# A change to a kernel

A Trainium2 kernel in raw Bass. Each change is traced through the code before it is run; then its result is given, and at the end why.

## The inputs

From the reference program:

~~~python
D_MODEL = 1024
BATCH = 1
SEQ = 256
DEPTH = 2
D_FF = 2816
A_HEADS = 8
A_KV_HEADS = 2
A_HEAD_DIM = 64
WINDOW = 128
A_BLOCK = 128
B_HEADS = 4
B_KEY_DIM = 128
B_VAL_DIM = 128
B_CHUNK = 64
C_HEADS = 16
C_Q_RANK = 256
C_KV_RANK = 256
C_NOPE = 64
C_ROPE = 32
C_V = 64
C_QBLOCK = 128
ROPE_THETA = 10000.0
LN_EPS = 1e-5
RMS_EPS = 1e-6
DEEPNORM_ALPHA = (2 * DEPTH) ** 0.25
DEEPNORM_BETA = (8 * DEPTH) ** -0.25
N_EVEN = (DEPTH + 1) // 2
N_ODD = DEPTH // 2
N_SUB = 3
A_Q_W = A_HEADS * A_HEAD_DIM
A_KV_W = A_KV_HEADS * A_HEAD_DIM
B_K_W = B_HEADS * B_KEY_DIM
B_V_W = B_HEADS * B_VAL_DIM
HYB_SPLITS = (A_Q_W, A_KV_W, A_KV_W, B_K_W, B_K_W, B_K_W, B_V_W, B_V_W)
HYB_IN = sum(HYB_SPLITS)
HYB_OUT = A_Q_W + B_V_W
MLA_DOWN = C_Q_RANK + C_KV_RANK + C_ROPE
F32 = jnp.float32
kernel_name = 'hybrid_swa_hgrn2_mla_macaron_deepnorm_adaln'
_drawn_inputs = setup_inputs
def setup_inputs(seed: int = 0) -> dict:
    key = jax.random.key(seed)
    ks = jax.random.split(key, 24)
    nrm = lambda k, shape, s: jax.random.normal(k, shape, F32) * s
    d = D_MODEL
    return {
        'x': nrm(ks[0], (BATCH, SEQ, d), 1.0),
        'c': nrm(ks[1], (BATCH, d), 1.0),
        'positions': jnp.broadcast_to(jnp.arange(SEQ, dtype=jnp.int32), (BATCH, SEQ)),
        'ada_w': nrm(ks[2], (DEPTH, d, N_SUB * 3 * d), 0.1 * d ** -0.5),
        'ada_b': nrm(ks[3], (DEPTH, N_SUB * 3 * d), 0.01),
        'ln_g': 1.0 + nrm(ks[4], (DEPTH, N_SUB, d), 0.01),
        'ln_b': nrm(ks[5], (DEPTH, N_SUB, d), 0.01),
        'ffn_w_gate': nrm(ks[6], (DEPTH, 2, d, D_FF), d ** -0.5),
        'ffn_w_up': nrm(ks[7], (DEPTH, 2, d, D_FF), d ** -0.5),
        'ffn_w_down': nrm(ks[8], (DEPTH, 2, D_FF, d), DEEPNORM_BETA * D_FF ** -0.5),
        'hyb_w_in': nrm(ks[9], (N_EVEN, d, HYB_IN), d ** -0.5),
        'hyb_w_out': nrm(ks[10], (N_EVEN, HYB_OUT, d), DEEPNORM_BETA * HYB_OUT ** -0.5),
        'attn_sink': nrm(ks[11], (N_EVEN, A_HEADS), 0.5),
        'hgrn_lb_logits': nrm(ks[12], (DEPTH + 1, B_K_W), 0.1),
        'hgrn_norm_w': 1.0 + nrm(ks[13], (N_EVEN, B_HEADS, B_VAL_DIM), 0.01),
        'mla_w_down': nrm(ks[14], (N_ODD, d, MLA_DOWN), d ** -0.5),
        'mla_q_norm': 1.0 + nrm(ks[15], (N_ODD, C_Q_RANK), 0.01),
        'mla_kv_norm': 1.0 + nrm(ks[16], (N_ODD, C_KV_RANK), 0.01),
        'mla_w_uq': nrm(ks[17], (N_ODD, C_Q_RANK, C_HEADS * (C_NOPE + C_ROPE)), C_Q_RANK ** -0.5),
        'mla_w_ukv': nrm(ks[18], (N_ODD, C_KV_RANK, C_HEADS * (C_NOPE + C_V)), C_KV_RANK ** -0.5),
        'mla_w_out': nrm(ks[19], (N_ODD, C_HEADS * C_V, d), DEEPNORM_BETA * (C_HEADS * C_V) ** -0.5),
    }
def setup_inputs(seed=0):
    import zlib
    import numpy as np
    out = dict(_drawn_inputs(seed))
    spreads = {}
    factors = {'ada_b': 6.899,
     'attn_sink': 8.0,
     'hgrn_lb_logits': 8.0,
     'hgrn_norm_w': 8.0,
     'mla_q_norm': 8.0,
     'mla_kv_norm': 8.0}
    for name, (base, spread) in spreads.items():
        noise = np.random.default_rng([zlib.crc32(name.encode()), seed]).standard_normal(out[name].shape)
        drawn = base * np.exp(spread * noise) if base else spread * noise
        out[name] = jnp.asarray(drawn.astype(out[name].dtype))
    for name, factor in factors.items():
        out[name] = (out[name] * factor).astype(out[name].dtype)
    return out
~~~

## The kernel

This version passes the check below. Parts that the changes do not touch are left out, as marked.

~~~python
import math
from contextlib import ExitStack
import numpy as np
import concourse.bass as bass
from concourse import mybir
F32 = mybir.dt.float32
F32R = mybir.dt.float32r
I32 = mybir.dt.int32
ALU = mybir.AluOpType
ACT = mybir.ActivationFunctionType
AX = mybir.AxisListType
P = 128
D = 1024
SEQ = 256
DFF = 2816
KD = D // P
NT = SEQ // P
# ... lines 18 to 28 left out
ADA_RING = 4
ADA_W = 1024
PIECES = KD * 3
def build(nc, A, out):
    subs = [("ffn", 0, 0), ("hyb", 0, 0), ("ffn", 0, 1), ("ffn", 1, 0), ("mla", 1, 0), ("ffn", 1, 1)]
    last_sub = len(subs) - 1
    n_slots = {"ffn": 3 * NCH, "hyb": 17, "mla": 15}
    base = [0]
    for kind, _, _ in subs:
        base.append(base[-1] + n_slots[kind])
    ALL_SLOTS = base[-1]
    ffn_units = [2 * NCH * sum(k == "ffn" for k, _, _ in subs[:s]) for s in range(len(subs) + 1)]
    with ExitStack() as ctx:
        def sb(name, shape, dt=F32):
            return ctx.enter_context(nc.sbuf_tensor(name, shape, dt))
        def sem(name):
            return ctx.enter_context(nc.semaphore(name))
# ... lines 46 to 48 left out
        x = sb("x", [P, NT, D])
        hT_hi = sb("hT_hi", [P, KD, SEQ], F32R)
        hT_lo = sb("hT_lo", [P, KD, SEQ], F32R)
        gate_row = sb("gate_row", [P, 3, D])
        fT_hi = sb("fT_hi", [P, NT, CW], F32R)
        fT_lo = sb("fT_lo", [P, NT, CW], F32R)
        arena = sb("arena", [P, 11264])
        ident = sb("ident", [P, P])
        ones = sb("ones", [P, P])
        cond = sb("cond", [P, 2, KD])
        ln_nat = sb("ln_nat", [96, P])
        ln_col = sb("ln_col", [P, 96])
        mod_G = sb("mod_G", [P, 6, KD])
        mod_B = sb("mod_B", [P, 6, KD])
        mod_1s = sb("mod_1s", [P, KD])
        stats = sb("stats", [P, 2, 6])
        mean_var = sb("mean_var", [P, 2])
        var_eps = sb("var_eps", [P, 1])
        rstd = sb("rstd", [P, 1])
# ... lines 68 to 73 stand in the diff
        ln_rows = arena[:, 8192:10240].rearrange("p (v n) -> p v n", v=2)
        spare_row = gate_row[:, 0, :]
        o_win = spare_row.rearrange("p (t n) -> p t n", t=NT)
        hf = arena[:, 0:2048].rearrange("p (d t n) -> p d t n", d=2, t=NT)
# ... lines 78 to 125 left out
        banks = [ctx.enter_context(nc.psum_tensor(f"bank{i}", [P, 512], F32)) for i in range(8)]
        Y = [[banks[0], banks[1]], [banks[2], banks[3]]]
        G = [banks[4], banks[5]]
        T = [banks[6], banks[7]]
        raw_full = [sem(f"raw_full{i}") for i in range(RAW)]
        hi_ready = sem("hi_ready")
        lo_ready = [sem(f"lo_ready{i}") for i in range(RING)]
        slot_used = sem("slot_used")
        ada_full = [sem(f"ada_full{i}") for i in range(ADA_RING)]
        acc_init = sem("acc_init")
# ... lines 136 to 142 stand in the diff
        ln_col_ready = sem("ln_col_ready")
        ada_cols = sem("ada_cols")
        ada_gate = sem("ada_gate")
        mods_ready = sem("mods_ready")
        gate_ready = sem("gate_ready")
# ... lines 148 to 162 left out
        h_ready = sem("h_ready")
# ... lines 164 to 225 left out
        ada = A["ada_w"].rearrange("l (p k) n -> l p k n", k=KD)
        ada_plan = {}
        for s, (kind, _, _) in enumerate(subs):
# ... lines 229 to 243 left out
        def hybrid_plan():
# ... lines 245 to 247 left out
            for n, piece in enumerate(pieces):
# ... lines 249 to 266 left out
        def mla_plan():
            yield from (("enter", 0), ("c", (0, 0)), ("enter", 1), ("c", (0, 1)), ("kr", (0, 0)), ("kr", (0, 1)),
# ... lines 269 to 293 left out
        def slot_size(j):
            for s, (kind, _, _) in enumerate(subs):
# ... lines 296 to 303 left out
            return 2 * m + jj if m < 2 else (4 + m - 2 if jj == 0 else None)
        def dS_before(m):
            return (0, 2, 4, 5)[m]
# ... lines 307 to 312 stand in the diff
            def __call__(self, ins):
                ins.then_inc(self.s, 1)
                self.n += 1
# ... lines 316 to 326 left out
        def _(sp):
            def load(j0, i, parts):
                if not (isinstance(i, int)) or j0 >= RAW:
                    j = j0 - RAW
                    sp.wait_ge(lo_ready[j % RING], j // RING + 1 + i)
                for dst, src in parts(w_raw[:, j0 % RAW, :]):
                    sp.dma_start(dst, src).then_inc(raw_full[j0 % RAW], 16)
            def block(w, rows, cols, width):
                def parts(raw):
                    k = (rows[1] - rows[0]) // P
                    v = raw[:, 0:k * width].rearrange("p (k n) -> p k n", k=k)
                    for h in range(2):
                        yield (v[:, h * k // 2:(h + 1) * k // 2, :],
                               w[rows[0] + h * k // 2 * P:rows[0] + (h + 1) * k // 2 * P, cols:cols + width]
                               .rearrange("(k p) n -> p k n", p=P))
                return parts
            def ffn_slot(l, half, kind, c):
                def parts(raw):
                    if kind < 2:
                        v = raw.rearrange("p (k n) -> p k n", k=4)
                        for n, w in enumerate((A["ffn_w_gate"], A["ffn_w_up"])):
                            yield (v[:, :, n * CW:(n + 1) * CW],
                                   w[l, half, kind * 512:kind * 512 + 512, bass.ds(c * CW, CW)]
                                   .rearrange("(k p) n -> p k n", p=P))
                    else:
                        for q in range(2):
# ... lines 353 to 359 stand in the diff
                        for q in range(3):
                            load(base[s] + 3 * c0 + q, i, ffn_slot(l, half, q, c0 + 2 * i))
                    ffn_walk(sp, s, body)
                if kind == "mla":
                    with nc.allow_non_contiguous_dma(reason="few words"):
                        sp.wait_ge(diff_ready, 2)
                        sp.dma_start(pos_col[:, :], A["positions"][0].rearrange("(t p) -> p t", p=P)).then_inc(mla_in, 16)
                        for v, w in enumerate((A["mla_q_norm"], A["mla_kv_norm"])):
                            sp.dma_start(norm_col[:, 2 * v:2 * v + 2], w[0].rearrange("(k p) -> p k", p=P))\
                                .then_inc(mla_in, 16)
                    for n in range(2):
                        load(base[s] + n, 0, block(A["mla_w_down"][0], (n * 512, n * 512 + 512), 0, 512))
                    load(base[s] + 2, 0, block(A["mla_w_down"][0], (0, D), 512, 32))
                    for g in range(4):
                        load(base[s] + 3 + 2 * g, 0, block(A["mla_w_uq"][0], (0, 256), g * 384, 384))
                        load(base[s] + 4 + 2 * g, 0, block(A["mla_w_ukv"][0], (0, 256), g * 512, 512))
                    for n in range(4):
                        load(base[s] + MOUT + n, 0, block(A["mla_w_out"][0], (n * 256, n * 256 + 256), 0, D))
                if kind == "hyb":
                    win = A["hyb_w_in"][0]
                    def mixer_inputs():
                        sp.wait_ge(x_ready, 2 * s)
                        sp.dma_start(lb_logits, A["hgrn_lb_logits"].rearrange("(o a) n -> o a n", o=1)
                                     .broadcast_to([P, 3, 512])).then_inc(mix_in, 16)
                        sp.dma_start(pos_row, A["positions"].broadcast_to([P, SEQ])).then_inc(mix_in, 16)
                        with nc.allow_non_contiguous_dma(reason="256 words"):
                            sp.dma_start(pos_col[:, :], A["positions"][0].rearrange("(t p) -> p t", p=P))\
                                .then_inc(mix_in, 16)
                        sp.dma_start(sink_cols[:, :], A["attn_sink"].broadcast_to([P, 8])).then_inc(mix_in, 16)
                        sp.dma_start(norm_row, A["hgrn_norm_w"].rearrange("o h n -> o (h n)").broadcast_to([P, 512]))\
                            .then_inc(mix_in, 16)
                    for g, (c0, width) in enumerate(HG):
                        for n in range(width * KD // SLOT):
                            rows = (n * 512, n * 512 + 512) if width == 512 else (0, D)
# ... lines 394 to 396 left out
                    for n in range(4):
                        load(base[s] + HOUT + n, 0, block(A["hyb_w_out"][0], (n * 256, n * 256 + 256), 0, D))
            for t in range(NT):
                sp.wait_ge(x_ready, 2 * last_sub + t + 1)
                sp.dma_start(out[0, t * P:(t + 1) * P, :], x[:, t, :]).then_inc(out_done, 16)
            sp.wait_ge(out_done, 32)
# ... lines 403 to 412 stand in the diff
                if a >= ADA_RING:
                    pool.wait_ge(acc_step, a - ADA_RING + 1 + 12 * i)
                k, v = divmod(n0, 3)
                pool.dma_start(ada_raw[:, a % ADA_RING, :],
# ... lines 417 to 435 stand in the diff
                                    base=0, pattern=[[-1, P]], channel_multiplier=1).then_inc(ident_ready, 1)
# ... lines 437 to 444 stand in the diff
                    pool.wait_ge(ho_done, 8)
                elif subs[s][0] == "mla":
                    pool.wait_ge(o_ready, O0 + 4)
                for v, w in enumerate((A["ln_g"], A["ln_b"])):
                    pool.dma_start(ln_rows[:, v, :], w[l, sub:sub + 1, :].broadcast_to([P, D]))\
                        .then_inc(ln_rows_in, 16)
                for t in range(NT):
# ... lines 452 to 458 left out
                    step(nc.gpsimd.tensor_tensor(x[:, t, :], x[:, t, :], ln_rows[:, 0, :], ALU.mult))
                    step.wait()
                    nc.gpsimd.tensor_tensor(x[:, t, :], x[:, t, :], ln_rows[:, 1, :], ALU.add).then_inc(x_ready, 1)
                pool.wait_ge(x_ready, 2 * (s + 1))
            for s, (kind, _, _) in enumerate(subs):
                if kind == "ffn":
                    for loop, nxt in enumerate(ada_plan[s]):
                        acc_start(nxt)
                        if loop == 0:
                            pool.wait_ge(h_ready, 2 * s + 2)
                        with pool.Fori(0, 2) as i:
                            for n in range(12):
                                ada_piece(nxt, n, i)
                if kind == "hyb":
# ... lines 473 to 492 left out
                    for j in range(2):
                        for d in range(2):
                            blk = tri[64 * j + 32 * d:64 * j + 32 * d + 32, d, 1, 64 * j:64 * j + 64]
                            step(nc.gpsimd.tensor_scalar(blk, blk, -1.0, None, ALU.add))
# ... lines 497 to 543 left out
                if kind == "mla":
# ... lines 545 to 548 left out
                    def rotate(x, t, done, outs):
# ... lines 550 to 555 left out
                        for out in outs:
                            nc.gpsimd.tensor_tensor(out[:, :, 0:16], rp[:, 0, 0:h, :], rp[:, 1, 0:h, :], ALU.subtract)
                            op = nc.gpsimd.tensor_tensor(out[:, :, 16:32], rp[:, 2, 0:h, :], rp[:, 3, 0:h, :], ALU.add)
# ... lines 559 to 584 left out
        def _(act):
            def split_hi(j0, i):
                if isinstance(i, int) and j0 >= ALL_SLOTS:
                    return
                act.wait_ge(raw_full[j0 % RAW], 32 * (j0 // RAW + 1 + RING // RAW * i))
                if j0 >= RING:
                    act.wait_ge(slot_used, j0 - RING + 1 + RING * i)
                n = slot_size(j0)
                nc.scalar.activation(w_hi[:, j0 % RING, 0:n], w_raw[:, j0 % RAW, 0:n], ACT.Copy).then_inc(hi_ready, 1)
            def enter(s, tiles):
                for t in tiles:
                    u = 2 * s + t
                    act.wait_ge(n_tr, 2 * u + 1)
                    if t == 0:
                        act.wait_ge(mods_ready, s + 1)
                    if u > 0:
                        act.wait_ge(h_ready, u)
                    for k in range(4):
                        mm = nc.scalar.activation(scratch[:, k * P:(k + 1) * P], G[t][:, k * P:(k + 1) * P],
                                                  ACT.Identity, bias=mod_B[:, s, k:k + 1], scale=mod_G[:, s, k:k + 1])
                    mm.then_inc(hf_act, 1)
                    act.wait_ge(hf_act, u + 1)
                    act.wait_ge(hf_dve, u + 1)
                    nc.scalar.activation(hT_hi[:, :, t * P:(t + 1) * P],
                                         scratch.rearrange("p (k n) -> p k n", k=KD), ACT.Copy).then_inc(h_hi_ready, 1)
            def attention_exp(m):
                act.wait_ge(s_max, m + 1)
                if m >= 4:
                    act.wait_ge(o_att, m - 3)
                for a in range(2):
                    op = nc.scalar.activation(win_s[:, m % 2, a, :], win_s[:, m % 2, a, :], ACT.Exp,
                                              bias=neg_max[:, m % 2, a:a + 1], accum_out=den[:, m % 4, a:a + 1])
# ... lines 617 to 634 stand in the diff
                        u = ffn_units[s] + 2 * c0 + 4 * i
                        nxt = base[s] + 3 * (c0 + 1)
                        fin = None if loop is not None else fin_of(s, c0)
                        for t in range(NT):
                            act.wait_ge(gu_done, u + t + 1)
                            nc.scalar.activation(sg[:, t, :], G[t][:, 0:CW], ACT.Silu).then_inc(silu_done, 1)
                            if t == 1 and fin is not None:
                                gate_half(fin, 0, T[0])
                            if t == 0 or c0 < NCH - 1:
                                split_hi(nxt + 2 * t, i)
                            act.wait_ge(hid_tr, u + t + 1)
                            nc.scalar.activation(fT_hi[:, t, :], T[t][:, 0:CW], ACT.Copy).then_inc(fT_hi_ready, 1)
                            if t == 0:
# ... lines 648 to 653 stand in the diff
                        if stage == "enter":
                            enter(s, (m,))
                            if m == 1:
# ... lines 657 to 708 left out
                        elif stage == "owin":
                            for half in range(2):
                                bank = banks[(6, 7, 2, 3)[2 * m + half]]
                                act.wait_ge(o_tr, O0 + 2 * m + half + 1)
                                nc.scalar.activation(hT_hi[:, 4 * half:4 * half + 4, m * P:(m + 1) * P],
                                                     bank[:, :].rearrange("p (k n) -> p k n", k=4), ACT.Copy)\
# ... lines 715 to 717 left out
                if kind == "hyb":
                    for stage, m in hybrid_plan():
# ... lines 720 to 752 left out
                        elif stage == "qk":
                            act.wait_ge(lb_done, 1)
                            for n in range(2):
                                act.wait_ge(qk_tr, n + 1)
                                nc.scalar.activation(qT[:, 2 * n:2 * n + 2, :], G[n][:, :], ACT.Copy).then_inc(qk_act, 1)
# ... lines 758 to 764 left out
                        elif stage == "owin":
                            if m == 0:
                                for n in range(3):
                                    split_hi(base[s] + 16 + n, 0)
# ... lines 769 to 780 left out
                        elif stage == "turn":
                            for n, (e, src, scale) in enumerate(((0, 4, 1.0), (1, 4, -1.0), (2, 5, 1.0), (3, 6, 1.0))):
# ... lines 783 to 801 left out
                        elif stage == "out" and m == (0, 1):
                            split_hi(base[s] + 19, 0)
        @block.vector
        def _(dve):
            step = Count(dve, dve_step)
            def split_lo(j0, i):
                if isinstance(i, int) and j0 >= ALL_SLOTS:
                    return
                dve.wait_ge(hi_ready, j0 + 1 + RING * i)
                n = slot_size(j0)
                nc.vector.tensor_tensor(w_lo[:, j0 % RING, 0:n], w_raw[:, j0 % RAW, 0:n],
                                        w_hi[:, j0 % RING, 0:n].bitcast(F32), ALU.subtract)\
                    .then_inc(lo_ready[j0 % RING], 1)
# ... lines 815 to 823 stand in the diff
                                               scalar=cond[:, 1, bass.ds(k + 4 * i, 1)], in1=acc[:, v * D:(v + 1) * D],
                                               op0=ALU.mult, op1=ALU.add).then_inc(acc_step, 1)
            def enter(s, tiles):
                for t in tiles:
                    u = 2 * s + t
                    dve.wait_ge(n_tr, 2 * u + 2)
                    if u > 0:
                        dve.wait_ge(h_ready, u)
                    if t == 0:
                        dve.wait_ge(mods_ready, s + 1)
                    for k in range(4, 8):
                        op = nc.vector.tensor_scalar(scratch[:, k * P:(k + 1) * P], T[t][:, (k - 4) * P:(k - 3) * P],
                                                     mod_G[:, s, k:k + 1], mod_B[:, s, k:k + 1], ALU.mult, ALU.add)
                    op.then_inc(hf_dve, 1)
                    dve.wait_ge(h_hi_ready, u + 1)
                    nc.vector.tensor_tensor(hT_lo[:, :, t * P:(t + 1) * P],
                                            scratch.rearrange("p (k n) -> p k n", k=KD),
                                            hT_hi[:, :, t * P:(t + 1) * P].bitcast(F32), ALU.subtract)\
                        .then_inc(h_ready, 1)
            def mods(s, bank):
                dve.wait_ge(ada_cols, s + 1)
                if s == 0:
                    nc.vector.tensor_scalar(mod_G[:, 0, :], bank[:, 8:16], 1.0, None, ALU.add)
                    nc.vector.tensor_copy(mod_B[:, 0, :], bank[:, 0:8]).then_inc(mods_ready, 1)
                    return
                step(nc.vector.tensor_scalar(mod_1s[:, :], bank[:, 8:16], 1.0, None, ALU.add))
                step.wait()
                g, b = ln_col[:, (s - 1) * 8:s * 8], ln_col[:, 48 + (s - 1) * 8:48 + s * 8]
                nc.vector.tensor_tensor(mod_G[:, s, :], mod_1s[:, :], g, ALU.mult)
                step(nc.vector.tensor_tensor(mod_B[:, s, :], mod_1s[:, :], b, ALU.mult))
                step.wait()
                nc.vector.tensor_tensor(mod_B[:, s, :], mod_B[:, s, :], bank[:, 0:8], ALU.add).then_inc(mods_ready, 1)
            def norm(s, t):
# ... lines 857 to 863 stand in the diff
                for half in range(2):
                    c = slice(half * 512, half * 512 + 512)
                    step(nc.vector.tensor_tensor(scratch[:, c], Y[t][half][:, :], gate_row[:, s % 3, c], ALU.mult))
                for half in range(2):
                    c = slice(half * 512, half * 512 + 512)
                    dve.wait_ge(dve_step, step.n - 1)
                    step(nc.vector.scalar_tensor_tensor(out=x[:, t, c], in0=x[:, t, c], scalar=ALPHA,
                                                        in1=scratch[:, c], op0=ALU.mult, op1=ALU.add))
                for half in range(2):
                    c = slice(half * 512, half * 512 + 512)
                    dve.wait_ge(dve_step, step.n - 1)
                    step(nc.vector.bn_stats(stats[:, half, :], x[:, t, c]))
# ... lines 876 to 878 left out
                nc.vector.tensor_scalar(var_eps[:, :], mean_var[:, 1:2], LN_EPS, None, ALU.add).then_inc(var_ready, 1)
                dve.wait_ge(rstd_ready, u + 1)
                nc.vector.tensor_scalar(x[:, t, :], x[:, t, :], mean_var[:, 0:1], rstd[:, 0:1],
                                        ALU.subtract, ALU.mult).then_inc(n_ready, 1)
            def hybrid(s):
                for stage, m in hybrid_plan():
                    if stage == "enter":
                        if m == 1:
                            enter(s, (1,))
                            split_lo(base[s] + 2, 0)
                    elif stage == "lb":
# ... lines 890 to 898 left out
                        step(nc.vector.tensor_tensor(lb_tmp, lb_logits[:, 0, :], lb_logits[:, 1, :], ALU.add))
                        step.wait()
                        step(nc.vector.tensor_tensor(lb_tmp, lb_tmp, lb_logits[:, 2, :], ALU.add))
# ... lines 902 to 904 left out
                        step(nc.vector.tensor_tensor(lb_rows[:, 0, :], lb_logits[:, 0, :], lb_tmp, ALU.mult))
                        step.wait()
                        nc.vector.tensor_scalar(lb_rows[:, 1, :], lb_rows[:, 0, :], -1.0, 1.0, ALU.mult, ALU.add)\
                            .then_inc(lb_done, 1)
                    elif stage == "proj":
                        if 2 * m[0] + m[1] >= 1:
                            split_lo(base[s] + 2 * m[0] + m[1] + 2, 0)
# ... lines 912 to 916 left out
                    elif stage == "S":
                        t, p = divmod(m, 4)
# ... lines 919 to 994 left out
                    elif stage == "hnorm":
# ... lines 996 to 999 left out
                        nc.vector.tensor_scalar(ssq[:, 4 * m:4 * m + 4], ssq[:, 4 * m:4 * m + 4], 1.0 / P, RMS_EPS,
                                                ALU.mult, ALU.add).then_inc(ms_ready, 1)
# ... lines 1002 to 1012 left out
            def mla(s):
                for stage, m in mla_plan():
# ... lines 1015 to 1044 left out
                    elif stage == "c":
                        t = m[1]
                        dve.wait_ge(sq_ready, R0 + t + 1)
                        c2 = slice(2 * t, 2 * t + 2)
                        step(nc.vector.tensor_reduce(ssq[:, c2], c_tmp[:, t, :].rearrange("p (v n) -> p v n", v=2),
                                                     AX.X, ALU.add))
                        step.wait()
                        nc.vector.tensor_scalar(ssq[:, c2], ssq[:, c2], 1.0 / 256, RMS_EPS, ALU.mult, ALU.add)\
                            .then_inc(ms_ready, 1)
                        dve.wait_ge(rms_ready, R0 + t + 1)
                        for v in range(2):
                            c = slice(v * 256, v * 256 + 256)
                            op = nc.vector.tensor_scalar(c_nat[:, t, c], banks[t][:, c], rms[:, 2 * t + v:2 * t + v + 1],
                                                         None, ALU.mult)
# ... lines 1059 to 1069 left out
                    elif stage == "qkT":
                        for t in range(NT):
                            for n, dst in enumerate((mqT, mkT)):
                                bank = banks[(6, 7, 0, 1)[2 * t + n]]
                                dve.wait_ge(qk4_tr, 2 * m + t + 1)
                                nc.vector.tensor_copy(dst[:, m % 2, :, t * P:(t + 1) * P],
                                                      bank[0:96, :].rearrange("p (h n) -> p h n", h=4))\
# ... lines 1077 to 1093 left out
                    elif stage == "owin":
                        for half in range(2):
                            out_lo(O0 + 2 * m + half, 4 * half, banks[(6, 7, 2, 3)[2 * m + half]], m)
                    for n in mla_split(stage, m):
                        split_lo(base[s] + n, 0)
            def out_lo(n, k0, bank, t):
                dve.wait_ge(o_hi, n + 1)
                hi = hT_hi[:, k0:k0 + 4, t * P:(t + 1) * P]
# ... lines 1102 to 1122 stand in the diff
                        u = ffn_units[s] + 2 * c0 + 4 * i
                        nxt = base[s] + 3 * (c0 + 1)
                        for t in range(NT):
                            dve.wait_ge(silu_done, u + t + 1)
                            nc.vector.tensor_tensor(hid[:, t, :], sg[:, t, :], G[t][:, CW:2 * CW], ALU.mult)\
                                .then_inc(hid_ready, 1)
                            if loop is not None and loop < len(plan):
                                for n in range((0, 2)[t], (2, 4)[t]):
                                    ada_piece(plan[loop], 6 * ((c0 - 1) % 5) + n, i)
                            if t == 0 or c0 < NCH - 1:
                                split_lo(nxt + 2 * t, i)
# ... lines 1134 to 1139 stand in the diff
                                    mods(fin_of(s, c0), T[1])
                            if loop is not None and loop < len(plan) and t == 1:
                                for n in range(4, 6):
                                    ada_piece(plan[loop], 6 * ((c0 - 1) % 5) + n, i)
# ... lines 1144 to 1148 left out
                norm(s, 0)
                if s < last_sub:
                    enter(s + 1, (0,))
                norm(s, 1)
# ... lines 1153 to 1167 stand in the diff
                if s > 0:
                    pe.wait_ge(n_ready, 2 * (s - 1) + t + 1)
                for k in range(KD):
                    bank = (G, T)[k // 4][t]
                    mm = nc.tensor.transpose(bank[:, (k % 4) * P:(k % 4 + 1) * P], x[:, t, k * P:(k + 1) * P],
                                             ident[:, :])
                    if k % 4 == 3:
                        mm.then_inc(n_tr, 1)
# ... lines 1176 to 1183 left out
            def out_project(s, n, t, slots, inputs):
# ... lines 1185 to 1189 left out
                for q in range(2):
                    for half in range(2):
                        k, w = 2 * n + q, slice(q * D + half * 512, q * D + half * 512 + 512)
                        tok = slice(t * P, (t + 1) * P)
                        mm = product(Y[t][half][:, :], hT_hi[:, k, tok], hT_lo[:, k, tok], w_hi[:, j0 % RING, w],
                                     w_lo[:, j0 % RING, w], k == 0, k == KD - 1)
# ... lines 1196 to 1202 left out
            def mla(s):
                for stage, m in mla_plan():
                    if stage == "enter":
                        enter(s, m)
                    elif stage in M_SLOT:
                        g, t = m
                        piece = mla_piece(stage, m)
                        width, tiles = {"c": (512, KD), "kr": (32, KD), "uq": (384, 2), "ukv": (512, 2)}[stage]
                        k0 = 2 if stage == "ukv" else 0
                        bank = banks[t + (2 if stage == "kr" else 0)]
                        if stage == "c":
                            pe.wait_ge(h_ready, 2 * s + t + 1)
# ... lines 1215 to 1243 left out
                    elif stage == "qkT":
# ... lines 1245 to 1247 left out
                        for t in range(NT):
                            if t == 0 and m > 0:
                                pe.wait_ge(qk4_ready, 4 * m)
                            for n, src in enumerate((q_nat, k_nat)):
                                bank = banks[(6, 7, 0, 1)[2 * t + n]]
# ... lines 1253 to 1300 left out
            def hybrid(s):
                for stage, m in hybrid_plan():
                    if stage == "enter":
                        enter(s, m)
                    elif stage == "proj":
                        g, t = m
                        width = HG[g][1]
                        if g == 0:
                            pe.wait_ge(h_ready, 2 * s + t + 1)
# ... lines 1310 to 1396 left out
                    elif stage == "turn":
                        for n, e in enumerate((0, 1, 2)):
# ... lines 1399 to 1409 left out
                        for j in range(2):
                            for h in range(4):
                                c = slice(h * P + 64 * j, h * P + 64 * j + 64)
# ... lines 1413 to 1415 left out
                    elif stage == "chain":
# ... lines 1417 to 1419 left out
                        for jj in range(2):
                            j = jj if d == 0 else 1 - jj
                            rows = slice(64 * j, 64 * j + 64)
                            first = m < 2 and jj == 0
                            if dS_index(m, jj) is not None:
                                if dS_index(m, jj) > 0:
                                    pe.wait_ge(S_ready, dS_index(m, jj))
                                for h in range(4):
                                    c = slice(h * P, (h + 1) * P)
# ... lines 1429 to 1433 left out
                            for h in range(4):
                                c = slice(h * P, (h + 1) * P)
# ... lines 1436 to 1444 left out
                        for k in range(4):
                            mm = nc.tensor.transpose(banks[4 + m][:, k * P:(k + 1) * P], hq[:, m, k * P:(k + 1) * P],
                                                     ident[:, :])
                        mm.then_inc(o_tr, 1)
# ... lines 1449 to 1463 stand in the diff
                    def up(t, c0, i, ks):
                        u = ffn_units[s] + 2 * c0 + 4 * i + t
                        for k in ks:
                            j0 = base[s] + 3 * c0 + k // 4
                            if k == 0:
                                if c0 == 0 and isinstance(i, int):
                                    pe.wait_ge(h_ready, 2 * s + t + 1)
# ... lines 1471 to 1474 left out
                            w = slice((k % 4) * 512, (k % 4 + 1) * 512)
                            tok = slice(t * P, (t + 1) * P)
                            mm = product(G[t][:, :], hT_hi[:, k, tok], hT_lo[:, k, tok],
                                         w_hi[:, j0 % RING, w], w_lo[:, j0 % RING, w], k == 0, k == KD - 1)
                            if k == 3 and t == 1:
                                mm.then_inc(slot_used, 1)
                        if ks[-1] == KD - 1:
                            mm.then_inc(gu_done, 1)
                    def turn(t, c0, i, frees_slot=False):
                        pe.wait_ge(hid_ready, ffn_units[s] + 2 * c0 + 4 * i + t + 1)
                        for q in range(2):
                            mm = nc.tensor.transpose(T[t][:, q * P:(q + 1) * P], hid[:, t, q * P:(q + 1) * P],
# ... lines 1487 to 1490 left out
                    def down(t, c0, i, frees_slot=False):
# ... lines 1492 to 1495 left out
                        for half in range(2):
                            for q in range(2):
                                w = slice(q * D + half * 512, q * D + half * 512 + 512)
                                mm = product(Y[t][half][:, :], fT_hi[:, t, q * P:(q + 1) * P],
                                             fT_lo[:, t, q * P:(q + 1) * P], w_hi[:, j0 % RING, w],
                                             w_lo[:, j0 % RING, w], c0 == 0 and q == 0, c0 == NCH - 1 and q == 1,
                                             slot_used if frees_slot and half == 0 and q == 0 else None)
# ... lines 1503 to 1509 left out
                    def body(c0, i, loop):
                        fin = None if loop is not None else fin_of(s, c0)
                        if fin is not None:
                            ada_cols_of(fin, T[1])
                        turn(0, c0, i)
                        if fin is not None:
                            ada_gate_of(fin, 1, G[0])
                        if c0 < NCH - 1:
                            up(1, c0, i, range(KD))
                            down(0, c0, i, frees_slot=True)
                            if fin is not None:
                                ada_gate_of(fin, 0, T[0])
# ... lines 1522 to 1530 stand in the diff
                            if fin is not None:
                                ada_gate_of(fin, 0, T[0])
                                pe.wait_ge(mods_ready, fin + 1)
                            up(1, c0, i, range(4, KD))
# ... lines 1535 to 1542 stand in the diff
                if kind == "hyb":
                    hybrid(s)
                if kind == "mla":
                    mla(s)
_INS = ["x", "c", "positions", "ada_w", "ada_b", "ln_g", "ln_b", "ffn_w_gate", "ffn_w_up", "ffn_w_down",
        "hyb_w_in", "hyb_w_out", "attn_sink", "hgrn_lb_logits", "hgrn_norm_w", "mla_w_down", "mla_q_norm",
        "mla_kv_norm", "mla_w_uq", "mla_w_ukv", "mla_w_out"]
def kernel(**inputs):
# ... lines 1551 to 1560 left out
    out = nc.dram_tensor("out_0_dram", (1, SEQ, D), F32, kind="ExternalOutput").ap()
# ... lines 1562 to 1564 left out
~~~

## The check

Each version is built for the chip and then run in the instruction-level simulator with its race detector on. The run must end, and the outputs must be finite and agree with the reference within bounds. A version can fail by a data race, a semaphore race, a deadlock, NaN or inf, wrong values, a read of memory that it has not written, or a refusal by the build. The simulator fills memory that was never written with NaN and refuses most reads of bytes that still belong to an earlier tile.

## Change 1, to the kernel above

~~~diff
--- before.py
+++ after.py
@@ -68,6 +68,7 @@
         neg_half = sb("neg_half", [P, 1])
         ada_raw = arena[:, 0:4096].rearrange("p (r n) -> p r n", r=ADA_RING)
         scratch = arena[:, 3072:4096]
+        acc_gate0 = arena[:, 10240:11264]
         acc = arena[:, 4096:7168]
         sg = arena[:, 7168:7680].rearrange("p (t n) -> p t n", t=NT)
         hid = arena[:, 7680:8192].rearrange("p (t n) -> p t n", t=NT)
@@ -136,7 +137,11 @@
         acc_bias = sem("acc_bias")
         acc_step = sem("acc_step")
         consts_in = sem("consts_in")
-        x_in = sem("x_in")
+        cond_in = sem("cond_in")
+        first_full = [sem(f"first_full{i}") for i in range(ADA_RING)]
+        first_bias = sem("first_bias")
+        gate_bias = sem("gate_bias")
+        x_in = [sem(f"x_in{t}") for t in range(NT)]
         ident_ready = sem("ident_ready")
         cond_ready = sem("cond_ready")
         ln_col_tr = sem("ln_col_tr")
@@ -307,6 +312,12 @@
         def S_last(m, jj):
             return {(0, 1): 1, (1, 1): 3, (2, 0): 2, (3, 0): 4}[m, jj]
         HSTEP = [(0, 0), (1, 1), (0, 1), (1, 0)]
+        FIRST = 2 * KD
+        def first_piece(a):
+            v, k = divmod(a, KD)
+            return k, slice(v * D, (v + 1) * D), acc[:, v * D:(v + 1) * D] if v < 2 else acc_gate0
+        def gate_base(s):
+            return (2, 0)[s] if s < 2 else 2 * s
         class Count:
             def __init__(self, eng, s):
                 self.eng, self.s, self.n = eng, s, 0
@@ -353,7 +364,12 @@
                             yield (raw[:, q * D:(q + 1) * D],
                                    A["ffn_w_down"][l, half, bass.ds(c * CW + q * P, P), :])
                 return parts
-            sp.wait_ge(acc_step, PIECES - 8)
+            sp.dma_start(cond[:, 0, :], A["c"][0].rearrange("(p k) -> p k", k=KD)).then_inc(cond_in, 16)
+            for a in range(FIRST):
+                if a >= ADA_RING:
+                    sp.wait_ge(acc_step, a - ADA_RING + 1)
+                k, cols, _ = first_piece(a)
+                sp.dma_start(ada_raw[:, a % ADA_RING, :], ada[0, :, k, cols]).then_inc(first_full[a % ADA_RING], 16)
             for s, (kind, l, half) in enumerate(subs):
                 if kind == "ffn":
                     def body(c0, i, loop):
@@ -403,10 +419,6 @@
         @block.gpsimd
         def _(pool):
             step = Count(pool, pool_step)
-            pool.dma_start(cond[:, 0, :], A["c"][0].rearrange("(p k) -> p k", k=KD)).then_inc(consts_in, 16)
-            for v, w in enumerate((A["ln_g"], A["ln_b"])):
-                pool.dma_start(ln_nat[48 * v:48 * v + 48, :],
-                               w.rearrange("l s (j p) -> (l s j) p", p=P)).then_inc(consts_in, 16)
             def ada_piece(s, n0, i):
                 l, sub = divmod(s, N_SUB)
                 a = s * PIECES + n0
@@ -417,19 +429,15 @@
                                ada[l, :, k + 4 * i, sub * 3 * D + v * D:sub * 3 * D + (v + 1) * D])\
                     .then_inc(ada_full[a % ADA_RING], 16)
             def acc_start(s):
-                n = s
-                if n > 0:
-                    pool.wait_ge(ada_gate, 2 * n)
+                if s == 1:
+                    pool.wait_ge(ada_cols, 1)
+                else:
+                    pool.wait_ge(ada_gate, gate_base(s))
                 nc.gpsimd.memset(acc, 0.0).then_inc(acc_init, 1)
-                pool.wait_ge(acc_init, n + 1)
+                pool.wait_ge(acc_init, s + 1)
                 l, sub = divmod(s, N_SUB)
                 pool.dma_start(acc[0:1, :], A["ada_b"][l:l + 1, sub * 3 * D:(sub + 1) * 3 * D])\
                     .then_inc(acc_bias, 16)
-            acc_start(0)
-            for n in range(ADA_RING):
-                ada_piece(0, n, 0)
-            for t in range(NT):
-                pool.dma_start(x[:, t, :], A["x"][0, t * P:(t + 1) * P, :]).then_inc(x_in, 16)
             step(nc.gpsimd.memset(ident[:, :], 0.0))
             step.wait()
             nc.gpsimd.affine_select(out=ident[:, :], in_=ident[:, :], compare_op=ALU.not_equal, fill=1.0,
@@ -437,8 +445,15 @@
             nc.gpsimd.memset(ones[:, :], 1.0).then_inc(ident_ready, 1)
             nc.gpsimd.memset(neg_half[:, :], -0.5).then_inc(ident_ready, 1)
             pool.wait_ge(ident_ready, 3)
-            for n in range(ADA_RING, PIECES):
-                ada_piece(0, n, 0)
+            for v, w in enumerate((A["ln_g"], A["ln_b"])):
+                pool.dma_start(ln_nat[48 * v:48 * v + 48, :],
+                               w.rearrange("l s (j p) -> (l s j) p", p=P)).then_inc(consts_in, 16)
+            pool.dma_start(x[:, 1, :], A["x"][0, P:2 * P, :]).then_inc(x_in[1], 16)
+            pool.wait_ge(acc_step, FIRST)
+            for a in range(FIRST, PIECES):
+                pool.wait_ge(acc_step, a - ADA_RING + 1)
+                k, cols, _ = first_piece(a)
+                pool.dma_start(ada_raw[:, a % ADA_RING, :], ada[0, :, k, cols]).then_inc(ada_full[a % ADA_RING], 16)
             def ln_tail(s):
                 l, sub = divmod(s, N_SUB)
                 if subs[s][0] == "hyb":
@@ -617,18 +632,22 @@
                 op.then_inc(s_exp, 1)
             def gate_half(s, half, bank):
                 w = 0.5 if subs[s][0] == "ffn" else 1.0
-                act.wait_ge(ada_gate, 2 * s + 2 - half)
+                act.wait_ge(ada_gate, gate_base(s) + 2 - half)
                 nc.scalar.activation(gate_row[:, s % 3, half * 512:half * 512 + 512], bank[:, :], ACT.Copy,
                                      bias=w, scale=w).then_inc(gate_ready, 1)
-            act.wait_ge(consts_in, 48)
+            act.dma_start(x[:, 0, :], A["x"][0, 0:P, :]).then_inc(x_in[0], 16)
+            act.wait_ge(acc_init, 1)
+            act.dma_start(acc[0:1, 0:2 * D], A["ada_b"][0:1, 0:2 * D]).then_inc(first_bias, 16)
+            act.dma_start(acc_gate0[0:1, :], A["ada_b"][0:1, 2 * D:3 * D]).then_inc(gate_bias, 16)
+            act.wait_ge(cond_in, 16)
             nc.scalar.activation(cond[:, 1, :], cond[:, 0, :], ACT.Silu).then_inc(cond_ready, 1)
-            gate_half(0, 1, G[0])
-            gate_half(0, 0, T[0])
-            for j in range(3):
-                split_hi(j, 0)
+            split_hi(0, 0)
             for s, (kind, _, _) in enumerate(subs):
                 if kind == "ffn":
-                    enter(s, range(NT))
+                    for t in range(NT):
+                        enter(s, (t,))
+                        if s == 0:
+                            split_hi(t + 1, 0)
                     if s > 0 and subs[s - 1][0] == "ffn":
                         split_hi(base[s] + 2, 0)
                     def body(c0, i, loop):
@@ -648,6 +667,9 @@
                                 if fin is not None:
                                     gate_half(fin, 1, G[0])
                                 split_hi(nxt + 1, i)
+                            elif fin == 1:
+                                gate_half(0, 1, G[1])
+                                gate_half(0, 0, G[1])
                     ffn_walk(act, s, body)
                 if kind == "mla":
                     for stage, m in mla_plan():
@@ -815,9 +837,9 @@
             def ada_piece(s, n0, i):
                 a = s * PIECES + n0
                 k, v = divmod(n0, 3)
-                dve.wait_ge(ada_full[a % ADA_RING], 16 * (a // ADA_RING + 1 + 3 * i))
+                dve.wait_ge(ada_full[a % ADA_RING], 16 * ((a - FIRST) // ADA_RING + 1 + 3 * i))
                 if n0 == 0:
-                    dve.wait_ge(acc_bias, 16 * (s + 1))
+                    dve.wait_ge(acc_bias, 16 * s)
                 if a > 2:
                     dve.wait_ge(acc_step, a - 2 + 12 * i)
                 nc.vector.scalar_tensor_tensor(out=acc[:, v * D:(v + 1) * D], in0=ada_raw[:, a % ADA_RING, :],
@@ -857,7 +879,7 @@
                 u = 2 * s + t
                 dve.wait_ge(y_ready, u + 1)
                 if t == 0:
-                    dve.wait_ge(gate_ready, 2 * (s + 1))
+                    dve.wait_ge(gate_ready, max(gate_base(s) + 2, 4))
                 if s > 0:
                     dve.wait_ge(x_ready, 2 * (s - 1) + t + 1)
                 dve.wait_ge(h_ready, 2 * s + 2 + (t == 1 and s < last_sub))
@@ -1102,21 +1124,34 @@
                 nc.vector.tensor_tensor(hT_lo[:, k0:k0 + 4, t * P:(t + 1) * P],
                                         bank[:, :].rearrange("p (k n) -> p k n", k=4), hi.bitcast(F32),
                                         ALU.subtract).then_inc(o_ready, 1)
+            def first_step(a):
+                k, _, part = first_piece(a)
+                if a < FIRST:
+                    dve.wait_ge(first_full[a % ADA_RING], 16 * (a // ADA_RING + 1))
+                else:
+                    dve.wait_ge(ada_full[a % ADA_RING], 16 * ((a - FIRST) // ADA_RING + 1))
+                if a > 0:
+                    dve.wait_ge(acc_step, a)
+                nc.vector.scalar_tensor_tensor(out=part, in0=ada_raw[:, a % ADA_RING, :], scalar=cond[:, 1, k:k + 1],
+                                               in1=part, op0=ALU.mult, op1=ALU.add).then_inc(acc_step, 1)
+            nc.vector.memset(acc[:, 0:2 * D], 0.0)
+            nc.vector.memset(acc_gate0, 0.0).then_inc(acc_init, 1)
             dve.wait_ge(cond_ready, 1)
-            for n in range(PIECES):
-                ada_piece(0, n, 0)
+            dve.wait_ge(first_bias, 16)
+            for a in range(FIRST):
+                first_step(a)
+            dve.wait_ge(gate_bias, 16)
             dve.wait_ge(ln_col_tr, 1)
             nc.vector.tensor_copy(ln_col[:, :], G[1][:, 0:96]).then_inc(ln_col_ready, 1)
-            dve.wait_ge(x_in, 32)
+            split_lo(0, 0)
             mods(0, T[1])
-            for j in range(3):
-                split_lo(j, 0)
             dve.wait_ge(ln_col_ready, 1)
             enter(0, (0,))
+            split_lo(1, 0)
             for s, (kind, _, _) in enumerate(subs):
                 if kind == "ffn":
                     enter(s, (1,))
-                    if s > 0 and subs[s - 1][0] == "ffn":
+                    if s == 0 or subs[s - 1][0] == "ffn":
                         split_lo(base[s] + 2, 0)
                     plan = ada_plan[s]
                     def body(c0, i, loop):
@@ -1134,6 +1169,9 @@
                             dve.wait_ge(fT_hi_ready, u + t + 1)
                             nc.vector.tensor_tensor(fT_lo[:, t, :], T[t][:, 0:CW], fT_hi[:, t, :].bitcast(F32),
                                                     ALU.subtract).then_inc(fT_ready, 1)
+                            if s == 0 and c0 == 0:
+                                for a in range(FIRST, FIRST + 2) if t == 0 else range(FIRST + 2, PIECES):
+                                    first_step(a)
                             if t == 0:
                                 split_lo(nxt + 1, i)
                                 if loop is None and fin_of(s, c0) is not None:
@@ -1153,15 +1191,16 @@
         @block.tensor
         def _(pe):
             def ada_cols_of(s, bank):
-                pe.wait_ge(acc_step, (s + 1) * PIECES)
                 for v in range(2):
+                    pe.wait_ge(acc_step, (s + 1) * PIECES if s > 0 else (v + 1) * KD)
                     for k in range(KD):
                         mm = nc.tensor.matmul(bank[:, v * KD + k:v * KD + k + 1],
                                               acc[:, v * D + k * P:v * D + (k + 1) * P], ones[:, 0:1],
                                               start=True, stop=True)
                 mm.then_inc(ada_cols, 1)
             def ada_gate_of(s, half, bank):
-                mm = nc.tensor.matmul(bank[:, :], ones[:, :], acc[:, 2 * D + half * 512:2 * D + half * 512 + 512],
+                part = (acc_gate0 if s == 0 else acc[:, 2 * D:3 * D])[:, half * 512:half * 512 + 512]
+                mm = nc.tensor.matmul(bank[:, :], ones[:, :], part,
                                       start=True, stop=True)
                 mm.then_inc(ada_gate, 1)
             def enter(s, t):
@@ -1449,15 +1488,14 @@
                     elif stage == "out":
                         out_project(s, *m, HOUT, 4)
             pe.wait_ge(ident_ready, 3)
-            pe.wait_ge(consts_in, 48)
+            pe.wait_ge(consts_in, 32)
             nc.tensor.transpose(G[1][:, 0:96], ln_nat[:, :], ident[0:96, 0:96]).then_inc(ln_col_tr, 1)
+            pe.wait_ge(x_in[0], 16)
+            enter(0, 0)
             ada_cols_of(0, T[1])
-            ada_gate_of(0, 1, G[0])
-            ada_gate_of(0, 0, T[0])
-            pe.wait_ge(x_in, 32)
-            pe.wait_ge(gate_ready, 2)
             pe.wait_ge(mods_ready, 1)
             pe.wait_ge(ln_col_ready, 1)
+            pe.wait_ge(x_in[1], 16)
             for s, (kind, _, _) in enumerate(subs):
                 if kind == "ffn":
                     plan = ada_plan[s]
@@ -1522,9 +1560,16 @@
                                 pe.wait_ge(mods_ready, fin + 1)
                             turn(1, c0, i)
                             if fin is not None:
-                                pe.wait_ge(gate_ready, 2 * fin + 2)
+                                pe.wait_ge(gate_ready, gate_base(fin) + 2)
+                            if fin == 1:
+                                ada_gate_of(0, 1, G[1])
                             up(0, c0 + 1, i, range(KD))
+                            if fin == 1:
+                                pe.wait_ge(gate_ready, 3)
+                                ada_gate_of(0, 0, G[1])
                             down(1, c0, i)
+                            if fin == 1:
+                                pe.wait_ge(gate_ready, 4)
                         else:
                             up(1, c0, i, range(4))
                             down(0, c0, i)
@@ -1535,8 +1580,9 @@
                             turn(1, c0, i, frees_slot=True)
                             down(1, c0, i)
                             if fin is not None:
-                                pe.wait_ge(gate_ready, 2 * fin + 2)
-                    enter(s, 0)
+                                pe.wait_ge(gate_ready, gate_base(fin) + 2)
+                    if s > 0:
+                        enter(s, 0)
                     up(0, 0, 0, range(KD))
                     enter(s, 1)
                     ffn_walk(pe, s, body)
~~~

### Trace

1. The diff, in order.
- New view `acc_gate0 = arena[:, 10240:11264]`.
- New semaphores `cond_in`, `first_full[4]`, `first_bias`, `gate_bias`, and `x_in` split in two.
- `FIRST = 16`, `first_piece` (v-major order, v=2 goes to `acc_gate0`), `gate_base` = 2, 0, 4, 6 and so on.
- SP: the `PIECES - 8` wait goes; SP loads `cond` and pieces 0..15 into `ada_raw`.
- Pool: `acc_start` waits change; constants and x tile 1 are loaded; then pieces 16..23.
- ACT: loads x tile 0 and the bias rows; the gate of sub 0 moves into the `fin == 1` body; `enter` is interleaved with `split_hi`.
- DVE: `ada_full` and `acc_bias` counts; `first_step`; `enter(0, (0,))` now comes after 16 pieces; pieces 16..23 run inside body c0=0.
- PE: columns after 8 and 16 pieces; `enter(0, 0)` early; gate 0 goes into G[1] late.

2. Space and legality. `arena` has 11264 columns, so `acc_gate0` ends exactly at its end. `ln_rows` is 8192:10240, `acc` 4096:7168, `sg` and `hid` 7168:8192. The view meets none of these. No buffer grows. The DVE memsets write fp32 SBUF.

3. Initialisation of the accumulators. DVE runs `nc.vector.memset(acc[:, 0:2 * D], 0.0)`, then the `acc_gate0` memset with `then_inc(acc_init, 1)`. The Trainium skill's TensorE page calls the Vector queue strict FIFO, so the second completion follows the first. ACT waits `acc_init, 1` before both bias DMAs. DVE waits `first_bias, 16` before piece 0 and `gate_bias, 16` before any v=2 piece. This closes.

4. SP ring, pieces 0..15. a=0..3 need no wait. a=4 waits `acc_step` 1, after piece 0 has been read from slot 0. a=15 waits 12. `first_step(15)` waits `first_full[3]` at 16*(15//4+1)=64, the fourth load on that semaphore. `acc_step` reaches a+1 after piece a. This closes.

5. Later ring counts. Pool's a=16..19 bring each `ada_full` to 16, and a=20..23 to 32. For sub 1, a=24, `(24-16)//4+1` = 3 gives 48, its third load. `acc_bias` for s=1 waits 16, the first bias that Pool now loads. `acc_start(1)` waits `ada_cols` 1, after the PE has read the sub 0 columns; its v=2 region is not used by sub 0. These agree.

6. Gate counts. Sub 1's gate gives `ada_gate` and `gate_ready` 1, 2; sub 0's then gives 3, 4. `gate_half(1, ...)` waits 1 and 2 by `gate_base(1)=0`, and `gate_half(0, ...)` waits 3 and 4. `norm(0)` waits 4, and `norm(1)` waits `max(2, 4)` = 4. `acc_start(2)` waits `ada_gate` 4. The PE puts the first half of gate 0 in G[1] after `turn(1)`, whose `hid_ready` wait means that DVE has finished reading G[1]. The second half follows `gate_ready` 3, and `gate_ready` 4 comes before the next body. No cycle appears: ACT reaches `gate_half(0, 1, G[1])` after its earlier t==1 work, while the PE needs 3 only after `up(0, c0+1)`.

7. PE start. `enter(0, 0)` writes G[0] and T[0]; the ln transpose uses G[1] and the columns use T[1]. `enter(s, 1)`, which reuses G[1] and T[1], follows the waits for `mods_ready` 1 and `ln_col_ready` 1. The x tiles are covered by `x_in[0]` and `x_in[1]`. The banks close.

8. Which arena bytes do the early `enter` and the late pieces share? `ada_raw = arena[:, 0:4096]` with four rows of 1024, so slot 3 is arena[:, 3072:4096]. `scratch = arena[:, 3072:4096]` is exactly the same 4 KiB per partition. Before the change all 24 pieces were consumed before DVE reached `enter(0, (0,))`, so the alias was harmless there. Now eight pieces are still to come.

9. Pool's trips over `for a in range(FIRST, PIECES)`:
- before the loop: `pool.wait_ge(acc_step, FIRST)`, 16.
- a=16: waits 13, slot 0.
- a=17: waits 14, slot 1.
- a=18: waits 15, slot 2.
- a=19: waits 19-4+1 = 16, slot 3, arena[:, 3072:4096].
- a=20: waits 17, so Pool stops here until `first_step(16)`.
All four DMAs are thus released by the completion of piece 15. The old reader of slot 3, piece 15, is covered. The question is whether the users of `scratch` are.

10. DVE after piece 15: `gate_bias` wait, `ln_col` copy, `split_lo(0, 0)`, `mods(0, T[1])`, then `enter(0, (0,))`. The last writes `scratch[:, 512:1024]` for k=4..7, waits `h_hi_ready`, and reads all of `scratch` for `hT_lo`. ACT's `enter(0, (0,))` writes `scratch[:, 0:512]` after `mods_ready` 1 and reads all of it into `hT_hi`. Then tile 1 does the same. `first_step(16)` comes only in body c0=0, after both tiles.

11. Does anything order a=19's DMA against these accesses? On the DMA side, Pool waits on `acc_step` 16 and earlier values only; no `h_ready` or `hf_*` wait stands before it. On the engine side, `ada_full[3]` is first waited on in `first_step(19)`, at body c0=0, t=1. ACT's waits are `n_tr`, `mods_ready`, `hf_act`, `hf_dve` and `h_ready`, none of them raised by that DMA. DVE's are likewise unrelated. The `ada_full` increment is therefore seen by nobody before `scratch` is used.

12. Could the ordinary ring protect it? For later subs Pool runs `if loop == 0: pool.wait_ge(h_ready, 2 * s + 2)` before its pieces, which puts slot 3 loads after both tiles have used `scratch`. The new straight-line loop for pieces 16..23 has no such line. That wait also sits later in Pool's program, so it cannot hold a=19 back.

13. Consequence. The DMA writes 3072:4096 with no order against the ACT and DVE writes and reads of the same bytes. If the DMA lands first, `enter` overwrites piece 19 and `first_step(19)` adds transposed activations to `acc_gate0`. If it lands amid `enter`, `hT` takes weights. Every placement permitted before `first_step(19)` is unordered against `scratch`, and landing after `enter` is only luck. a=23 (slot 3) waits `acc_step` 20, after tile 1's `enter`, so it is safe.

14. Remaining place: `acc_gate0` is read by the PE late in sub 0, after `ada_cols_of(1)` waits `acc_step` 48, so pieces 16..23 are in. It closes.

15. Weighing: counts, banks and gate order hold. The one fault is the load of piece 19 into the bytes of `scratch` while `enter(0, ...)` uses them, unordered on every schedule. Wrong values could follow, but the race detector should meet the overlapping accesses first. The forecast is a data race.

Verdict before the run: it fails with a data race (chance of passing: 4 in 100).

### Result

The version failed with a data race.

~~~text
RaceCondition: Single-core race (core 0)
WRITE(arena) without proper synchronization with prior op WRITE(arena) that updates ada_full3 to 16, but this WRITE only waited on ada_full3 >= 0. The prior op is SDMA packets on SWDGE queue 0 (qPoolDynamic) engines 0,1,2,3,4,5,6,7,8,9,10,11,12,13,14,15 (#6 on engine 0).
Prior Instruction I-956 :  PL DMACopy wait:S[acc_step]>=16 out=[dt.float32@arena_set+3072:[[11264, 128], [1, 1024]]] in=[dt.float32@in_ada_w_dram_set+29696:[[73728, 128], [1, 1024]]] queue=qPoolDynamic mode=Copy oob_is_err=True cce_op=AluOpType.bypass single_packet=False ant_dge_precooked=False  update:S[ada_full3]+=16
Current Instruction I-3428 : DVE TensorScalarPtr wait:S[mods_ready]>=1 out=[dt.float32@arena_set+3584:[[11264, 128], [1, 128]]] in=[dt.float32@bank6_set:[[512, 128], [1, 128]], dt.float32@mod_G_set+4:[[48, 128], [1, 1]], dt.float32@mod_B_set+4:[[48, 128], [1, 1]]] op0=AluOpType.mult reverse0=False op1=AluOpType.add reverse1=False apply_transpose=False is_tensor_scalar_addr=False is_scalar_tensor_tensor=False is_tensor_tensor_scan=False negate_second_output=False 
~~~

## Trying a fix

Steps 9 to 13 found this fault. I-956, waiting only `acc_step` 16, is piece 19 writing arena+3072; I-3428 is DVE's first `enter(0, (0,))` write at arena+3584, inside `scratch`. The slot 3 load must wait for both tiles, which `h_ready` 2 certifies.

~~~diff
--- before.py
+++ after.py
@@ -452,4 +452,6 @@
             pool.wait_ge(acc_step, FIRST)
             for a in range(FIRST, PIECES):
+                if a % ADA_RING == ADA_RING - 1:
+                    pool.wait_ge(h_ready, 2)
                 pool.wait_ge(acc_step, a - ADA_RING + 1)
                 k, cols, _ = first_piece(a)
~~~

`h_ready` 2 follows DVE's last `scratch` read, and through `h_hi_ready` ACT's too, so piece 19 lands after both tiles. A deadlock is the new risk, but x tile 1 is issued before the wait, and body c0=0 needs pieces 16 to 18 before 19. The next `h_ready` increment comes after `first_step(19)`. Ring counts and space are unchanged. The remaining doubt is a fault in the late gate or left-out lines that the first race hid. Chance of passing: 86 in 100.

The patched version passed the check.

The run confirms that this race is gone and that no second fault shows in the check; the patched version was not run on a chip. The patch cures the fault: piece 19 now waits for the last `scratch` reads of both tiles, and only its overlap with `enter` is given up. At a=23 the added wait is already met, since Pool has passed the same wait at a=19. No other printed place needs mending.

## Why change 1 failed

A wait that frees a ring slot orders a load after the reader of that slot's earlier piece and after whatever is ordered before the awaited increment. It does not order the load against another user of the same bytes that comes later. Before the change, DVE waited for and consumed every piece before `enter`. The rule comes from the code and message. On the other side, the Trainium skill's DMA page says that only the full completion increment shows that the data has landed, and neither ACT nor DVE waits for that of piece 19 before `enter`. A chip has the same unordered writes, so piece 19 or the activations can be corrupted (not run).

The trace in hindsight. The forecast of a data race was right. Steps 8 to 11 decided it, and they hold. Step 12 named the wait that guards later subs, which is the form the repair took. The pass of the patched version supports steps 3 to 7 and 14 on counts, banks and gate order in the simulator. The wrong values of step 13 were not seen, because the race detector stopped the run first.

To carry over. When part of a load sequence is moved past the first use of a buffer that aliases its ring, check that each remaining load into the shared bytes, together with the read of its data, is ordered wholly before or wholly after each use of the alias. A wait for the last reader of the ring slot does not show that by itself.
